# A change to a kernel

A Trainium2 kernel in Tile. Each change is traced through the code before it is run; then its result is given, and at the end why.

## The inputs

From the reference program:

~~~python
D_MODEL = 1024
BATCH = 1
SEQ = 2048
DEPTH = 2
DEC_BATCH = 1
DEC_SEQ = 64
PAST_LEN = 256
CHUNK = 64
HEAD_DIM = 64
N_HEADS_A = 16
N_KV_A = 2
WINDOW_A = 128
PAST_CHUNKS_A = WINDOW_A // CHUNK
N_HEADS_B = 16
PAST_CHUNKS_B = 8
REL_CLIP_B = 128
T5_BUCKETS = 32
T5_MAX_DIST = 128
WIDTH_A = N_HEADS_A * HEAD_DIM
WIDTH_B = N_HEADS_B * HEAD_DIM
IN_A = 2 * WIDTH_A + 2 * N_KV_A * HEAD_DIM
IN_B = 2 * WIDTH_B + 2 * N_HEADS_B * HEAD_DIM
EPS = 1e-6
NEG_INF = -1e30
kernel_name = 'hybrid_streaming_swa_sink_chunkband_step'
_drawn_inputs = setup_inputs
def setup_inputs(seed: int = 0) -> dict:
    key = jax.random.key(seed)
    ks = jax.random.split(key, 20)
    f32 = jnp.float32
    la = min(WINDOW_A, PAST_LEN)
    lb = min(PAST_CHUNKS_B * CHUNK, PAST_LEN)
    nrm = lambda k, shape, s=1.0: (jax.random.normal(k, shape, f32) * s).astype(f32)
    return {
        'x_prompt': nrm(ks[0], (BATCH, SEQ, D_MODEL)),
        'x_sample': nrm(ks[1], (DEC_BATCH, DEC_SEQ, D_MODEL)),
        'cache_k_a': nrm(ks[2], (DEC_BATCH, la, N_KV_A, HEAD_DIM)),
        'cache_v_a': nrm(ks[3], (DEC_BATCH, la, N_KV_A, HEAD_DIM)),
        'cache_k_b': nrm(ks[4], (DEC_BATCH, lb, N_HEADS_B, HEAD_DIM)),
        'cache_v_b': nrm(ks[5], (DEC_BATCH, lb, N_HEADS_B, HEAD_DIM)),
        't5_table': nrm(ks[6], (T5_BUCKETS, N_HEADS_A), 0.3),
        'norm_a': 1.0 + nrm(ks[7], (D_MODEL,), 0.02),
        'w_in_a': nrm(ks[8], (D_MODEL, IN_A), D_MODEL ** -0.5),
        'q_norm_a': 1.0 + nrm(ks[9], (HEAD_DIM,), 0.02),
        'k_norm_a': 1.0 + nrm(ks[10], (HEAD_DIM,), 0.02),
        'sinks_a': nrm(ks[11], (N_HEADS_A,), 0.5),
        'w_out_a': nrm(ks[12], (WIDTH_A, D_MODEL), WIDTH_A ** -0.5),
        'norm_b': 1.0 + nrm(ks[13], (D_MODEL,), 0.02),
        'w_in_b': nrm(ks[14], (D_MODEL, IN_B), D_MODEL ** -0.5),
        'q_norm_b': 1.0 + nrm(ks[15], (HEAD_DIM,), 0.02),
        'k_norm_b': 1.0 + nrm(ks[16], (HEAD_DIM,), 0.02),
        'rel_bias_b': nrm(ks[17], (N_HEADS_B, 2 * REL_CLIP_B + 1), 0.3),
        'w_out_b': nrm(ks[18], (WIDTH_B, D_MODEL), WIDTH_B ** -0.5),
    }
def setup_inputs(seed=0):
    import zlib
    import numpy as np
    out = dict(_drawn_inputs(seed))
    spreads = {}
    factors = {'t5_table': 2.804,
     'norm_a': 2.834,
     'q_norm_a': 8.0,
     'sinks_a': 64.0,
     'norm_b': 2.726,
     'q_norm_b': 8.0,
     'rel_bias_b': 4.377}
    for name, (base, spread) in spreads.items():
        noise = np.random.default_rng([zlib.crc32(name.encode()), seed]).standard_normal(out[name].shape)
        drawn = base * np.exp(spread * noise) if base else spread * noise
        out[name] = __import__('jax').numpy.asarray(drawn.astype(out[name].dtype))
    for name, factor in factors.items():
        out[name] = (out[name] * factor).astype(out[name].dtype)
    return out
~~~

## The kernel

This version passes the check below. Parts that the changes do not touch are left out, as marked.

~~~python
import math
from contextlib import ExitStack
import concourse.bass as bass
import concourse.tile as tile
from concourse import mybir
from concourse.masks import make_identity
from concourse._compat import with_exitstack
F32 = mybir.dt.float32
F32R = mybir.dt.float32r
F16 = mybir.dt.float16
I32 = mybir.dt.int32
AF = mybir.ActivationFunctionType
ALU = mybir.AluOpType
AX = mybir.AxisListType
P = 128
D = 1024
KC = 8
SEQ = 2048
TS = 64
TOK = SEQ + TS
UT = 256
NU = SEQ // UT
NT = SEQ // P
NO = 8
OT = TOK // NO
HD = 64
CA = 128
CB = 256
# ... lines 29 to 31 left out
WB = 3
XB = 4
XN = 7
EARLY = 3
MORE = 4.7
WN = 12
AVG_A = 5.02
AL, AP_ = 0.7, 4
BL, BP_ = 1.8, 4
FR = 0.6
KEEP = [1, 1] + [0] * (NU - 1)
PACE_B = 2.45
PACE_S = 2.9
# ... lines 45 to 50 stand in the diff
    tc: tile.TileContext,
    x0: bass.AP,
    x0_rows: bass.AP,
    w_kv_a: bass.AP,
    w_qg_a: bass.AP,
    w_o_a: bass.AP,
    w_in_b: bass.AP,
    w_o_b: bass.AP,
    norms: bass.AP,
    qk_gain: bass.AP,
    k_gain_row: bass.AP,
    sinks: bass.AP,
    t5_table: bass.AP,
    t5_onehot: bass.AP,
    rel_rev: bass.AP,
# ... lines 66 to 80 left out
):
    nc = tc.nc
    cp = ctx.enter_context(tc.tile_pool(name="cp", bufs=1))
    sb = ctx.enter_context(tc.tile_pool(name="sb", bufs=2))
    pp = ctx.enter_context(tc.tile_pool(name="pp", bufs=2, space=bass.MemoryType.PSUM))
    dr = ctx.enter_context(tc.tile_pool(name="dr", bufs=1, space=bass.MemoryType.DRAM))
    uid = [0]
    def const(shape, name, dt=F32):
        return cp.tile(shape, dt, tag=name, name=name)
    def t(tag, shape, bufs=2, dt=F32):
        uid[0] += 1
        return sb.tile(shape, dt, tag=tag, name=f"{tag}_{uid[0]}", bufs=bufs)
    def psum(tag, cols, bufs, pool=None):
        uid[0] += 1
        return (pool or pp).tile([P, cols], F32, tag=tag, name=f"{tag}_{uid[0]}", bufs=bufs)
    scores_pool = [None]
    psum_a = psum_b = lambda tag, cols, bufs: psum(tag, cols, bufs, scores_pool[0])
    load = nc.sync.dma_start
    store = nc.sync.dma_start
# ... lines 100 to 116 left out
    held = {}
# ... lines 118 to 132 left out
    S_W, C_B, G_B = (lambda h, i=i: scl[:, h, i : i + 1] for i in range(3))
# ... lines 134 to 142 left out
    def scan(i=None):
        if pending:
            j, raw = pending.pop()
# ... lines 146 to 149 left out
        if i is not None:
            raw = t("scan", [P, 512], 2)
            dst = raw if i < 80 else raw.rearrange("p (e c) -> p e c", e=2)
            behind(load(dst, scan_source(i)).ins, held["last"])
            pending.append((i, raw))
    def times(dst, a, c):
        nc.vector.tensor_scalar(dst, a, c, 1.0, op0=ALU.mult, op1=ALU.mult)
# ... lines 157 to 175 left out
    def everywhere(h, o):
        ps = psum("tp", 512, 1)
        nc.tensor.matmul(ps[:, 0:3], ones[0:1, 0:1].to_broadcast([1, P]), o, start=True, stop=True)
        nc.vector.tensor_copy(scl[:, h], ps[:, 0:3])
    def input_top(h):
        mv = most[:, 8 * h : 8 * h + 8]
        nc.vector.tensor_tensor(mv, mv, gain[:, 1, :], op=ALU.mult)
        largest(h, 8 * h, 8 * h + 8)
    def input_across(h):
        across(h, h + 1)
        e, r, o = row[:, 16:17], row[:, 17:18], row[:, 20:23]
# ... lines 187 to 193 stand in the diff
    def output_top():
        largest(8, 64, 80)
        largest(9, 80, 84)
    def output_across():
        across(8, 10)
        nc.vector.tensor_reduce(row[:, 10:11], row[:, 0:8], axis=AX.X, op=ALU.max)
        nc.vector.scalar_tensor_tensor(
            row[:, 9:10], row[:, 10:11], float(D), row[:, 9:10], op0=ALU.mult, op1=ALU.max
# ... lines 202 to 204 left out
        times(o[:, 0:1], r[:, 0:1], WB_)
        nc.vector.scalar_tensor_tensor(
            o[:, 1:2], r[:, 1:2], 8.0, r[:, 2:3], op0=ALU.mult, op1=ALU.mult
# ... lines 208 to 214 left out
    def scale_work(hp, u, e):
        at = 2 * u + e
# ... lines 217 to 278 left out
        load(near, bass.AP(tensor=src.tensor, offset=src.offset, ap=[[VL - 1, P], [1, 256]]))
# ... lines 280 to 293 left out
        load(b, bass.AP(tensor=src.tensor, offset=src.offset, ap=[[VL - 1, P], [P * VL, 4], [1, 256]]))
# ... lines 295 to 297 left out
    def copy_caches(i):
        dst, src, n = (
# ... lines 300 to 306 left out
    og = [dr.tile([P, KC, TOK], F32, tag=n, name=n) for n in ("oga", "ogb")]
# ... lines 308 to 313 left out
    class Background:
        def __init__(self):
            self.queue, self.anchors, self.cost, self.lazy = [], {}, 0.0, False
        def put(self, cost, fn, urgent=False, lazy=False, weights=False):
# ... lines 318 to 327 left out
        def anchor(self, *instructions):
            for r in instructions:
                self.anchors[r.ins.engine] = r.ins
# ... lines 331 to 347 left out
        def drain(self, budget, most=KC):
# ... lines 349 to 356 left out
        def share(self, least, parts, few):
            left = sum(it.weights for it in self.queue)
            self.drain(max(least, self.cost / parts), 1 if left <= few else 2)
    bg = Background()
    def load_weights(g, *specs, scale=None):
        dt = F32R if scale is None else F16
        chunks, raws = [], []
        for src, C in specs:
            J = 512 // C
            for c in range(KC // J):
                chunks.append((src[c // 2, :, J * (c % 2) : J * (c % 2 + 1), :], C, J, J * c))
        spare = 3 if len(specs) > 1 else 0
        def fetch():
# ... lines 370 to 376 stand in the diff
                rv = raw.rearrange("p (k c) -> p k c", k=J)
                held["w"] = load(rv, src).ins
                raws.append(rv)
        def split(i, w):
# ... lines 381 to 388 stand in the diff
                elif g is None:
                    nc.scalar.copy(wh, rv)
                    nc.vector.tensor_tensor(wl, rv, wh.bitcast(F32), op=ALU.subtract)
                else:
                    for j in range(J):
                        s = (gain[:, 0], scale)[g][:, k0 + j : k0 + j + 1]
                        r = nc.scalar.activation(wh[:, j, :], rv[:, j, :], AF.Identity, scale=s)
                        if C == 256:
                            held["wh"] = r.ins
                        nc.vector.scalar_tensor_tensor(
                            wl[:, j, :], rv[:, j, :], s, wide(wh[:, j, :]),
                            op0=ALU.mult, op1=ALU.subtract,
                        )
                fetch()
            return fn
        ws, todo = [], []
        for i, (_, C, J, k0) in enumerate(chunks):
# ... lines 406 to 418 left out
    def weights_of(w, k):
        wt, j = w[k]
        bg.run(wt.item)
        return wt.h[:, j, :], wt.l[:, j, :]
    def parts_of(xx, T, joint):
        if joint:
            return xx[:, : 4 * T].rearrange("p (k s) -> p k s", k=2), None
        v = xx[:, : 4 * T].rearrange("p (e k s) -> p e k s", e=2, k=2)
        return v[:, 0], v[:, 1]
    def load_act(
        src, o, T, squares=False, joint=False, lead=None, cache=None, cached=False, dt=F32R,
        rows=None, scale=None,
    ):
        x = Item()
        x.parts, x.items, x.squares, x.sum = [], [], [], []
# ... lines 434 to 439 stand in the diff
                held["last"] = load(wide(xx[:, : 4 * T]), kept(c)).ins
                x.parts.append(parts_of(xx, T, joint))
            return x
        def fetch():
            c = len(raws)
            if c < 4:
                raw = t("xraw", [P, 2 * OT], XB)
                rv = raw[:, : 2 * T].rearrange("p (k s) -> p k s", k=2)
                held["last"] = load(rv, src[:, 2 * c : 2 * c + 2, o : o + T]).ins
                raws.append(rv)
        def split(c):
            def fn():
# ... lines 452 to 458 stand in the diff
                    cast = nc.scalar.activation(hi, rv, AF.Identity, scale=scale)
                    nc.vector.scalar_tensor_tensor(lo, rv, scale, hi, op0=ALU.mult, op1=ALU.subtract)
                else:
                    if rows is not None:
                        (nc.vector, nc.gpsimd)[c % 2].tensor_tensor(
                            rv, rv, rows[:, :T].unsqueeze(1).to_broadcast([P, 2, T]), op=ALU.mult
                        )
                    cast = nc.scalar.copy(hi, rv)
                    nc.gpsimd.tensor_tensor(lo, rv, wide(hi), op=ALU.subtract)
                if not squares and "first" in held:
                    behind(cast.ins, held["square"])
                    if c:
                        behind(cast.ins, held["first"])
# ... lines 472 to 479 stand in the diff
        def square(c):
            def fn():
                s2 = t("res", [P, 2 * OT], 2)[:, : 2 * T].rearrange("p (k s) -> p k s", k=2)
                sq = nc.scalar.activation(s2, raws[c], AF.Square)
                if lead is not None and c > 0:
                    behind(sq.ins, held["wh"])
                held["square"] = sq.ins
                part = t("o1" if x.sum else "G", [P, 256])
                nc.vector.tensor_tensor(part[:, :T], s2[:, 0], s2[:, 1], op=ALU.add)
                if x.sum:
                    nc.vector.tensor_tensor(x.sum[0][:, :T], x.sum[0][:, :T], part[:, :T], op=ALU.add)
                else:
                    x.sum.append(part)
                fetch()
            return fn
        for _ in range(XB):
# ... lines 496 to 504 left out
    def token_scales(unit, x, ps):
# ... lines 506 to 509 left out
        _, T, tiles = unit
# ... lines 511 to 525 left out
    def token_rows(unit):
        _, T, tiles = unit
        ps = psum("tp", 512, 1)
        for i, (tt, _, _) in enumerate(tiles):
# ... lines 530 to 533 left out
        rows = t("rows", [P, UT], 1)
        nc.vector.tensor_scalar(rows[:, :T], ps[:, :T], HB, 1.0, op0=ALU.mult, op1=ALU.mult)
        return rows
    def row_scales(unit):
        _, T, tiles = unit
        w = len(tiles)
        tt = tiles[0][0]
        acc = t("ms", [P, 8])
        for i, (_, t0, n) in enumerate(tiles):
            r0 = (tt + i) * P
            for h in range(2):
                raw = t("xraw", [P, 2 * OT], XB)
# ... lines 546 to 556 left out
    def project(tile_, xc, w, C, res, ps=None):
        tt, t0, n = tile_
        ps = ps or psum("pj", 512, 2)
        for k in range(KC):
            wh, wl = weights_of(w, k)
# ... lines 562 to 576 left out
    def evacuate(layer, tt, n, ps, C, G, b=None):
# ... lines 578 to 588 left out
        for dst, src in pieces:
# ... lines 590 to 612 left out
    def evacuate_sample(hp, ps, g):
        a = t("pa", [P, 384], 4)
        lo, hi = halves
# ... lines 616 to 620 left out
        low = t("res", [P, 2 * OT], 2)[lo, 0:512]
        nc.scalar.activation(low, ps[hi], AF.Identity, scale=sc[hi])
# ... lines 623 to 630 left out
    def head_norm(n, src, spread=True):
# ... lines 632 to 652 left out
        def scale():
            fv = f[0][:n, :H]
            sv = src.rearrange("p (h d) -> p h d", d=HD)
            nc.vector.tensor_tensor(sv, sv, fv.unsqueeze(2).to_broadcast([n, H, HD]), op=ALU.mult)
        return [bg.put(0.15 * H, squares, True), bg.put(0.1 * H, scale, True)]
    def gate(n, g):
        def fn():
            W = g.shape[1]
            e = t("sq", [P, 256], 2)
            nc.scalar.activation(e[:n, :W], g, AF.Tanh, scale=0.5)
            nc.vector.scalar_tensor_tensor(g, e[:n, :W], 1.0, g, op0=ALU.add, op1=ALU.mult)
        return [bg.put(0.3, fn)]
    def split_v(n, src, vt):
        sv = src.rearrange("p (h d) -> p h d", d=HD)
        nc.scalar.copy(vt[:n, :, 0:HD], sv)
        nc.gpsimd.tensor_tensor(vt[:n, :, HD:P], sv, vt[:n, :, 0:HD].bitcast(F32), op=ALU.subtract)
    def store_kv(layer, rows, kn, v, kdst, vdst):
# ... lines 670 to 677 stand in the diff
    VT = t("values", [P, NT, 2, P], 1, F32R)
    KSA = const([P, CB + TS], "KSA", F32R)
    KSB = const([P, CB + TS], "KSB", F32R)
    VS = const([P, 3, 2, P], "VS", F32R)
    def split_to(dst_hi, dst_lo, src, scale=None):
        if scale is None:
            a = nc.scalar.copy(dst_hi, src)
            b = nc.vector.tensor_tensor(dst_lo, src, wide(dst_hi), op=ALU.subtract)
        else:
            a = nc.scalar.activation(dst_hi, src, AF.Identity, scale=scale)
            b = nc.vector.scalar_tensor_tensor(
# ... lines 689 to 694 stand in the diff
        load(raw[:, :C], ktsrc)
        if both:
            split_to(KSA[0:64, 0:C], KSA[64:128, 0:C], raw[0:64, :C])
            split_to(KSB[64:128, 0:C], KSB[0:64, 0:C], raw[64:128, :C])
        else:
            load(r2[0:64, :C], ktsrc[64:128, :])
            split_to(KSA[0:64, 0:C], KSA[64:128, 0:C], raw[0:64, :C])
            split_to(KSB[0:64, 0:C], KSB[64:128, 0:C], r2[0:64, :C])
        rvv = rv[:, : C].rearrange("p (c h d) -> p c h d", h=2, d=HD)
        load(rvv, vsrc)
        nt = C // P
        for c in range(nt):
            split_to(VS[:, c, :, 0:HD], VS[:, c, :, HD:P], rvv[:, c])
    def transpose(out, in_):
        n = in_.shape[0]
        nc.tensor.transpose(out, in_, ident[:n, :n])
# ... lines 711 to 713 left out
    turn = [0]
# ... lines 715 to 723 left out
    class Filler:
# ... lines 725 to 727 left out
        def add(self, prefetch, weights, gen, early=True):
# ... lines 729 to 731 left out
        def step(self):
            if self.gen is None:
# ... lines 734 to 741 left out
                if self.n + 1 < len(self.jobs):
                    nxt = self.jobs[self.n + 1]
# ... lines 744 to 746 left out
                if self.n + EARLY < len(self.jobs):
                    nxt = self.jobs[self.n + EARLY]
# ... lines 749 to 756 left out
            if not self.attending:
                bg.drain(FR * c)
# ... lines 759 to 763 left out
    finished = {}
    def layer_a():
# ... lines 766 to 768 left out
        def add_unit(qd, place, unit):
            u, T, tiles = unit
# ... lines 771 to 776 left out
            def prefetch():
# ... lines 778 to 780 left out
                cache = None if qd < KEEP[u] else xs[0]
# ... lines 782 to 796 left out
            def take_kv(it, ps):
                tt, t0, n = it.tile
                last = u == NU
# ... lines 800 to 807 left out
            def take_qg(it, ps):
                tt, t0, n = it.tile
# ... lines 810 to 812 left out
            def both(gens):
# ... lines 814 to 885 left out
        def keys(it):
            for q in it.knorm:
                bg.run(q)
            tt, t0, n = it.tile
            tp = psum_a("sa", 512, 4)[:, :n]
# ... lines 891 to 903 left out
        def turned(it, done):
            tp = psum("tp", 512, 1)
# ... lines 906 to 944 left out
        def scores(it):
# ... lines 946 to 949 left out
            tt, t0, n = it.tile
# ... lines 951 to 956 left out
            K = (KA, KB)[kv]
            if u == NU:
                K = (KSA, KSB)[kv]
                k0, nk, b0 = 0, CA + TS, 0
                it.vts = [(VS[:, 0, kv], P), (VS[:TS, 1, kv], TS)]
            elif tt == 0:
                k0, nk, b0 = 0, P, P
                it.vts = [(VT[:, 0, kv], P)]
            else:
                k0, nk, b0 = (tt - 1) * P, 2 * P, 0
# ... lines 967 to 969 left out
            for h in range(4):
                if h % 2 == 0:
                    S = psum_a("sa", 512, 4)
# ... lines 973 to 978 left out
            for j in range(2):
                p = t("p", [P, 640], 3)
                pv = p.rearrange("p (h k) -> p h k", h=2)
# ... lines 982 to 1003 left out
        def values(it):
            qd = it.qd
            tt, t0, n = it.tile
            ph = t("ph", [P, 5, 256], 2, F32R)
            pl = t("pl", [P, 5, 256], 2, F32R)
            hi, lo = [], []
            for c, (vt, kn) in enumerate(it.vts):
                PT = psum_a("sa", 512, 4)
                for h in range(4):
                    transpose(PT[:kn, h * n : (h + 1) * n], it.pe[h // 2][:n, h % 2, c * P : c * P + kn])
                hi.append(ph[:kn, 2 * c : 2 * c + 2, :].rearrange("p a b -> p (a b)")[:, : 4 * n])
                lo.append(pl[:kn, 2 * c : 2 * c + 2, :].rearrange("p a b -> p (a b)")[:, : 4 * n])
                bg.anchor(*split_to(hi[c], lo[c], PT[:kn, : 4 * n]))
            it.hi, it.lo = hi, lo
        def outputs(it):
            qd = it.qd
            tt, t0, n = it.tile
            hi, lo = it.hi, it.lo
            O = psum("o", 512, 1)
# ... lines 1023 to 1058 left out
                    outputs(items[i - 1])
                filler.to(end)
                assert i + 3 >= N or items[i + 3].ready
        return pipeline
    def gate_t(GT, n, scale=0.5):
        J = GT.shape[1]
        gt = t("gt", [P, 256], 1)
# ... lines 1066 to 1072 stand in the diff
        for hh, rows in enumerate(halves):
            nc.scalar.copy(o1v[rows], Ov[64:128, :, hh, :])
# ... lines 1075 to 1081 stand in the diff
        st.w, st.x, st.bias, st.emit = {}, {}, {}, {}
        def add_unit(hp, unit):
            u, T, tiles = unit
            it = Item()
            it.hp, it.unit, it.ready = hp, unit, False
            its.append(it)
            last = u == NU
            cols = slice(2 * hp * HD, (2 * hp + 2) * HD)
            def prefetch():
                for j in range(NO):
                    assert finished["x1", j] == 2 or j * OT >= u * UT + T
                rows = None if hp else token_rows(unit)
                st.x[hp, u] = x = load_act(
                    x1, u * UT, T, False, T == TS, None, xs[1], hp > 0, F16, rows
                )
                return x
            def weights(*m):
                if hp not in st.emit:
                    (st.w[hp],), _, st.emit[hp] = load_weights(1, (w_in_b[hp], 512), scale=gsb[:, hp])
                st.emit[hp](*m)
            def gen():
                xc = st.x.pop((hp, u))
# ... lines 1104 to 1110 stand in the diff
                    if last:
                        pr, sums = evacuate_sample(hp, out[0], it.gate[:, e])
                        it.prs.append(pr)
                        v, kn = pr[:n, 256:384], pr[n:, 0:128]
                        it.todo += [sums] + head_norm(P, pr[:, 0:128]) + gate(P, it.gate[:, e, 0:HD])
                        it.todo.append(
                            store_kv(1, slice(n, P), kn, v, kb_s[192:256, cols], vb_s[192:256, cols])
# ... lines 1118 to 1121 left out
                    pr = evacuate_b(hp, tt, out[0], it.gate[:, e])
                    it.prs.append(pr)
# ... lines 1124 to 1138 left out
        for hp in range(8):
            for unit in order:
                add_unit(hp, unit)
        def queries(it):
            for q in it.todo:
                bg.run(q)
            u, T, tiles = it.unit
# ... lines 1146 to 1148 left out
            tp = psum("tp", 512, 1)
            if u == NU:
                transpose(tp[:, 0:P], it.prs[0][:, 0:P])
                kd = [a[:, CB : CB + TS] for a in (KSA, KSB)]
                q1, q2 = ([QS[:, 2 * e + hh, hh * T : hh * T + T] for hh in range(2)] for e in range(2))
            else:
                for pr, (tt, t0, n) in zip(it.prs, tiles):
                    for j in range(2):
                        transpose(tp[:, j * T + t0 : j * T + t0 + n], pr[:n, j * P : (j + 1) * P])
                it.q1 = t("q1", [P, 2, UT], 2, F32R)
                it.q2 = low_queries().rearrange("p (h s) -> p h s", h=2)
                kd = [a[:, u * UT : (u + 1) * UT] for a in (KA, KB)]
                q1, q2 = ([q[:, hh] for hh in range(2)] for q in (it.q1, it.q2))
            qt = [tp[r, 0:T] for r in halves]
            kt = [tp[r, T : 2 * T] for r in halves]
# ... lines 1164 to 1172 stand in the diff
                        q2[hh][rows], qt[hh], qsc[rows, 1:2], q1[hh][rows].bitcast(F32),
                        op0=ALU.mult, op1=ALU.subtract,
                    )
                    nc.vector.scalar_tensor_tensor(
                        kd[hh][halves[1 - hh]], kt[hh], gk[rows], kd[hh][rows].bitcast(F32),
                        op0=ALU.mult, op1=ALU.subtract,
                    )
                    if it in its[-2:]:
                        nc.scalar.activation(
                            q1[hh][halves[1 - hh]], qt[hh], AF.Identity, scale=qsc[rows, 1:2]
                        )
                return fn
            it.todo = [bg.put(1.0, low(hh, rows), True) for hh, rows in enumerate(halves)]
        def scores(it, i, h):
            u, T, tiles = it.unit
            hp = it.hp
            if hp not in st.bias:
                st.bias[hp] = [bias_tile(1, 2 * hp + e) for e in range(2)]
            tt, t0, n = tiles[i]
            if i == 0 and h == 0:
                for q in it.todo:
                    bg.run(q)
# ... lines 1195 to 1201 stand in the diff
                n, nk, o, w = P, CB + TS, 0, 1
                nc.gpsimd.memset(p[:, nk : 3 * P], 0.0)
                for e in range(4):
                    nc.tensor.matmul(
                        S[:, :nk], QS[:, 2 * (e % 2) + e // 2], (KSA, KSB)[e // 2], start=e == 0, stop=e == 3
                    )
                soft = [(r, st.bias[hp][e][r, b0 : b0 + nk], 0) for e, (r, b0) in enumerate(zip(halves, (256, 320)))]
            else:
                kt0 = max(tt - 4, 0)
                K, k0, nk, w = (KA, KB)[h], kt0 * P, (tt - kt0 + 1) * P, 4
                near, b0 = max(nk - 256, 0), 640 - nk
                o = 512 - near
                for c0, c1 in ((0, near), (near, nk)):
                    if c0 == c1:
                        continue
                    kk = K[:, k0 + c0 : k0 + c1]
                    dst = S[:n, o + c0 : o + c1]
                    nc.tensor.matmul(dst, it.q1[:, h, t0 : t0 + n], kk, start=True, stop=False)
                    nc.tensor.matmul(dst, it.q2[:, h, t0 : t0 + n], kk, start=False, stop=True)
                soft = [(slice(0, n), st.bias[hp][h][:, b0 : b0 + nk], 2 * i + h)]
            for r, b, c in soft:
                mi = nc.vector.tensor_tensor_reduce(
# ... lines 1224 to 1234 stand in the diff
                if u == NU:
                    nc.gpsimd.tensor_tensor(
                        G[:, 0:HD], it.gate[:, 0, 0:HD], it.sm[:, 0:1].to_broadcast([P, HD]), op=ALU.mult
                    )
                    return
                for e in range(len(tiles)):
                    nc.gpsimd.tensor_tensor(
                        G[:n, e * P : (e + 1) * P].rearrange("p (h d) -> p h d", d=HD),
                        it.gate[:n, e].rearrange("p (h d) -> p h d", d=HD),
# ... lines 1244 to 1279 stand in the diff
                vs = VS[:, c].rearrange("p h d -> p (h d)")
                nc.tensor.matmul(O[:, 0:256], it.ph[0][:, c, 0:P], vs, start=c == 0, stop=False)
                nc.tensor.matmul(O[:, 0:256], it.pl[0][:, c, 0:P], vs, start=False, stop=c == 2)
            it.o = o = t("o1", [P, 256])[:, 0:HD]
            for hh, r in enumerate(halves):
                nc.scalar.copy(o[r], O[r, hh * P : hh * P + HD])
            for hh, r in enumerate(halves):
                nc.vector.tensor_tensor(o[r], O[r, hh * P + HD : (hh + 1) * P], o[r], op=ALU.add)
            nc.gpsimd.tensor_tensor(o, it.G[:, 0:HD], o, op=ALU.mult)
        def sample_turned(it):
            tp = psum("o", 512, 1)
            transpose(tp[0:HD, 0:P], it.o)
            o = t("o1", [P, 256])[:, 0:TS]
            for hh, r in enumerate(halves):
                nc.scalar.activation(o[r], tp[0:HD, hh * TS : (hh + 1) * TS], AF.Identity, scale=0.5)
            store(og[1][:, it.hp, SEQ:TOK], o)
            finished[1, NU] = finished.get((1, NU), 0) + 1
# ... lines 1297 to 1339 stand in the diff
            for q in Q2:
# ... lines 1341 to 1349 stand in the diff
                c0 = filler.done
                end, near = c0 + (2 * PACE_S if sample else 4 * PACE_B), 1e9
                if x + 2 < len(its):
                    near = its[x + 2].mark
                    if its[x + 1].unit[0] == NU or its[x + 2].unit[0] == NU:
                        near += MORE
                    end = max(its[x + 2].mark, min(end, its[x + 3].mark - 1.0 if x + 3 < len(its) else end))
                def goal(s):
                    filler.to(c0 + min((end - c0) * s / (2 * len(heads)), (near - c0) * s / NS))
                for y, (i, h) in enumerate(heads):
# ... lines 1360 to 1389 stand in the diff
        if "sums" not in held:
            held["sums"] = t("row", [P, VL], 2)
        assert b <= 6 * P or "scored" in held
        if b <= cut:
            c = (a + 4 * P) % cut
            return BT[:, c : c + b - a]
        return held["sums"][:, a - cut : b - cut]
    def sum_squares(first, o, rv):
        s2 = t("p", [P, 640], 3)[:, : 2 * OT].rearrange("p (k s) -> p k s", k=2)
        nc.scalar.activation(s2, rv, AF.Square)
        ends = sorted({o, o + OT} | {x for x in (cut - 4 * P, cut) if o < x < o + OT})
        for a, b in zip(ends, ends[1:]):
            dst, x = sums(a, b), s2[:, :, a - o : b - o]
            nc.vector.tensor_tensor(dst, x[:, 0] if first else dst, x[:, 1], op=ALU.add)
            if not first:
                nc.vector.tensor_tensor(dst, dst, x[:, 0], op=ALU.add)
    def block_scales(o):
        tiles = [tt for tt in range(NT) if o < (tt + 1) * P <= o + OT]
# ... lines 1408 to 1411 left out
    def output_jobs(layer, half, xin, xout):
# ... lines 1413 to 1424 left out
        def add_unit(j):
# ... lines 1426 to 1434 left out
            def gen():
                oc = st.x.pop(j)
                w = st.w
                for m in range(4):
# ... lines 1439 to 1442 left out
                    for k in range(KC):
                        oh, ol = (a[:, k % 2, :] for a in oc.parts[k // 2])
                        wh, wl = (a[:, m * P : (m + 1) * P] for a in weights_of(w, k))
# ... lines 1446 to 1476 left out
    with tc.manual_schedule(engines={mybir.EngineType.PE}):
# ... lines 1478 to 1483 left out
        with tc.tile_pool(name="pa", bufs=4, space=bass.MemoryType.PSUM) as scores_pool[0]:
            attend_a()
        with tc.tile_pool(name="pb", bufs=2, space=bass.MemoryType.PSUM) as scores_pool[0]:
# ... lines 1487 to 1510 left out
def kernel(**inputs):
# ... lines 1512 to 1523 left out
    ins = {}
# ... lines 1525 to 1575 left out
    for name, arr in ins.items():
        arr = np.ascontiguousarray(arr)
        arrays[f"in_{name}_dram"] = arr
        args.append(
            nc.dram_tensor(f"in_{name}_dram", arr.shape, _mybir.dt.from_np(arr.dtype), kind="ExternalInput").ap()
        )
    for i, shape in enumerate(_OUTS):
        args.append(nc.dram_tensor(f"out_{i}_dram", shape, _mybir.dt.float32, kind="ExternalOutput").ap())
# ... lines 1584 to 1591 left out
~~~

## The check

Each version is built for the chip and then run in the instruction-level simulator with its race detector on. The run must end, and the outputs must be finite and agree with the reference within bounds. A version can fail by a data race, a semaphore race, a deadlock, NaN or inf, wrong values, a read of memory that it has not written, or a refusal by the build. The simulator fills memory that was never written with NaN and refuses most reads of bytes that still belong to an earlier tile. Tile gives a tile its slot at its first write; tiles of one tag take their slots in the order in which the code first writes them, while other ready work may be reordered; a deadlock over slots is found when the kernel is built.

## Change 1, to the kernel above

~~~diff
--- before.py
+++ after.py
@@ -45,6 +45,8 @@
 QY = 1
 NS = 4
 HB, WB_, PB, VB = 2.0 ** 10, 2.0 ** 14, 2.0 ** 14, 16.0
+LAG = 3
+HALF = 5 * 2 * P
 @with_exitstack
 def hybrid_encoder_kernel(
     ctx: ExitStack,
@@ -187,7 +189,7 @@
         powers(row[:, h : h + 1], e, r)
         times(o[:, 0:1], r, WB_)
         times(o[:, 1:2], e, 1 / (HB * WB_))
-        times(o[:, 2:3], e, 0.5 / (VB * PB))
+        times(o[:, 2:3], e, 0.5 / VB)
     def input_scales(h):
         everywhere(h, row[:, 20:23])
         nc.vector.tensor_scalar(gsb[:, h], gain[:, 1, :], S_W(h), 1.0, op0=ALU.mult, op1=ALU.mult)
@@ -370,7 +372,9 @@
             c = len(raws)
             if c < len(chunks):
                 src, C, J, _ = chunks[c]
-                if spare and c % 2 and c > WB:
+                if scale is not None:
+                    raw = t("wl", [P, 512], WN)
+                elif spare and c % 2 and c > WB:
                     raw = t("p", [P, 640], 3)[:, :512]
                 else:
                     raw = t("wraw", [P, 512], WB)
@@ -381,8 +385,12 @@
             def fn():
                 _, C, J, k0 = chunks[i]
                 rv = raws[i]
-                w.h = wh = t("wh", [P, J, C], WN, dt)
-                w.l = wl = t("wl", [P, J, C], WN, dt)
+                if scale is None:
+                    wh, wl = (t(x, [P, J, C], WN, dt) for x in ("wh", "wl"))
+                else:
+                    both = t("wh", [P, 2, C], WN, dt)
+                    wh, wl = both[:, 0:1], both[:, 1:2]
+                w.h, w.l = wh, wl
                 if g is None and scale is not None:
                     nc.scalar.activation(wh, rv, AF.Identity, scale=scale)
                     nc.vector.scalar_tensor_tensor(wl, rv, scale, wh, op0=ALU.mult, op1=ALU.subtract)
@@ -434,6 +442,20 @@
         raws = []
         def kept(c):
             return cache[:, o * 2 * KC + 4 * c * T : o * 2 * KC + 4 * (c + 1) * T]
+        def place(c):
+            if dt == F32R:
+                return t("xx", [P, 4 * OT], XN, dt)
+            if c % 2 == 0:
+                x.pair = t("xx", [P, 8 * OT], XN, dt)
+            return x.pair[:, 4 * T * (c % 2) : 4 * T * (c % 2 + 1)]
+        if cached and dt == F16:
+            for c in (0, 2):
+                xx = t("xx", [P, 8 * OT], XN, dt)
+                held["last"] = load(
+                    xx[:, : 8 * T], cache[:, o * 2 * KC + 4 * c * T : o * 2 * KC + 4 * (c + 2) * T]
+                ).ins
+                x.parts += [parts_of(xx[:, 4 * T * e : 4 * T * (e + 1)], T, joint) for e in range(2)]
+            return x
         if cached:
             for c in range(4):
                 xx = t("xx", [P, 4 * OT], XN, dt)
@@ -452,7 +474,7 @@
                 if len(raws) <= c:
                     bg.run(x.squares[c - XB])
                 rv = raws[c]
-                xx = t("xx", [P, 4 * OT], XN, dt)
+                xx = place(c)
                 xh, xl = parts = parts_of(xx, T, joint)
                 hi, lo = (xh[:, :, :T], xh[:, :, T:]) if joint else (xh, xl)
                 if scale is not None:
@@ -472,8 +494,13 @@
                     if c == 3:
                         held.pop("first")
                 x.parts.append(parts)
-                if cache is not None:
+                if cache is not None and dt == F32R:
                     store(kept(c), wide(xx[:, : 4 * T]))
+                elif cache is not None and c % 2:
+                    store(
+                        cache[:, o * 2 * KC + 4 * (c - 1) * T : o * 2 * KC + 4 * (c + 1) * T],
+                        x.pair[:, : 8 * T],
+                    )
                 if not squares:
                     fetch()
             return fn
@@ -670,8 +697,11 @@
         def fn():
             ko = t("ko", [P, 2 * HD], 1)
             nc.gpsimd.tensor_tensor(ko[rows], kn, kgr[rows, layer, :], op=ALU.mult)
-            store(kdst, ko[rows])
-            store(vdst, v)
+            if layer:
+                held["later"].append(lambda: (store(kdst, ko[rows]), store(vdst, v)))
+            else:
+                store(kdst, ko[rows])
+                store(vdst, v)
         return bg.put(0.1, fn)
     KA = const([P, SEQ], "KA", F32R)
     KB = const([P, SEQ], "KB", F32R)
@@ -689,6 +719,8 @@
                 dst_lo, src, scale, wide(dst_hi), op0=ALU.mult, op1=ALU.subtract
             )
         return a, b
+    def split_at(x, c):
+        return x[:, :c], x[:, c:]
     def load_cache(ktsrc, vsrc, C, both):
         st = t("res", [P, 2 * OT], 2)
         raw, r2, rv = st[:, 0:256], st[:, 128:256], st[:, 256:512]
@@ -1066,7 +1098,8 @@
         gtv = gt[:, : J * n].rearrange("p (j s) -> p j s", j=J)
         nc.scalar.activation(gtv, GT, AF.Identity, scale=scale)
         return gtv
-    def finish_pairs(Ov, gtv, n, dst):
+    held["later"] = []
+    def finish_pairs(Ov, gtv, n, dst, later=False):
         J = gtv.shape[1]
         o1 = t("o1", [P, 256])
         o1v = o1[:, : J * n].rearrange("p (j s) -> p j s", j=J)
@@ -1075,7 +1108,10 @@
         for hh, rows in enumerate(halves):
             nc.vector.tensor_tensor(o1v[rows], Ov[0:64, :, hh, :], o1v[rows], op=ALU.add)
         nc.gpsimd.tensor_tensor(o1v, gtv, o1v, op=ALU.mult)
-        store(dst, o1v)
+        if later:
+            held["later"].append(lambda: store(dst, o1v))
+        else:
+            store(dst, o1v)
     def layer_b():
         its = []
         st = Item()
@@ -1104,7 +1140,11 @@
                 it.prs, it.todo = [], []
                 it.gate = t("pb", [P, 2, P], 5)
                 if "VH" not in held:
-                    held["VH"] = t("values", [P, NT, 2, P], 1, F16)
+                    held["VH"], held["two"] = (
+                        x.rearrange("p (a b c) -> p a b c", b=2, c=P)
+                        for x in split_at(t("values", [P, 4 * NT * P], 1, F16), 2 * NT * P)
+                    )
+                    held["turn"] = 0
                 for e, (tt, t0, n) in enumerate(tiles):
                     out = []
                     c = yield from project((tt, t0, n), xc, st.w[hp], 512, out)
@@ -1164,9 +1204,11 @@
             for hh, rows in enumerate(halves):
                 nc.scalar.activation(q1[hh][rows], qt[hh], AF.Identity, scale=qsc[rows, 1:2])
                 nc.scalar.activation(kd[hh][rows], kt[hh], AF.Identity, scale=gk[rows])
-            if it not in its[-2:]:
+            def copies():
                 for hh, rows in enumerate(halves):
                     load(q1[hh][halves[1 - hh]].bitcast(F32), q1[hh][rows].bitcast(F32))
+            if it not in its[-2:]:
+                held["later"].append(copies)
             def low(hh, rows):
                 def fn():
                     nc.vector.scalar_tensor_tensor(
@@ -1195,7 +1237,6 @@
                 it.sm = t("sm", [P, 4], 3)
                 it.nm = t("nm", [P, 4], 3)
                 it.p, it.ph, it.pl = {}, {}, {}
-                it.base = 0 if u == NU else max(tt - 4, 0)
             S = psum_b("sb", 1024, 2)
             it.p[i, h] = p = t("p", [P, 640], 3)
             if u == NU:
@@ -1224,11 +1265,18 @@
                     out=p[r, :nk], in0=S[r, o : o + nk], in1=b,
                     op0=ALU.add, op1=ALU.min, scale=1.0, scalar=3e38, accum_out=it.nm[r, c : c + 1],
                 )
+            if u != NU:
+                nc.vector.tensor_scalar(
+                    it.nm[:, c : c + 1], it.nm[:, c : c + 1], math.log(PB), 1.0,
+                    op0=ALU.add, op1=ALU.mult,
+                )
             ex = nc.scalar.activation(
                 p[:n, :nk], p[:n, :nk], AF.Exp,
                 scale=-1.0, bias=it.nm[:n, c : c + 1], accum_out=it.sm[:n, c : c + 1],
             )
             bg.anchor(mi, ex)
+            if u != NU:
+                parts(it, i, h, p, nk // P)
             if c == w - 1:
                 nc.vector.reciprocal(it.sm[:n, :w], it.sm[:n, :w])
                 it.G = G = t("G", [P, 256])
@@ -1244,36 +1292,38 @@
                         it.sm[:n, 2 * e : 2 * e + 2].unsqueeze(2).to_broadcast([n, 2, HD]),
                         op=ALU.mult,
                     )
-        def values(it, i, h, short):
-            u, T, tiles = it.unit
-            tt, t0, n = tiles[i]
+        def parts(it, i, h, p, m):
+            held["turn"] = r = (held["turn"] + 1) % 3
+            it.two = it.two if i or h else {}
+            it.two[i, h] = two = held["two"][:, 5 * r : 5 * r + m]
+            pv = p.rearrange("p (c q) -> p c q", q=P)[:, :m]
+            hi = nc.scalar.copy(two[:, :, 0, :], pv)
+            lo = nc.gpsimd.tensor_tensor(two[:, :, 1, :], pv, two[:, :, 0, :], op=ALU.subtract)
+            bg.anchor(hi, lo)
+        def turn_p(it, i, h):
             if i == 0:
-                it.ph[h], it.pl[h] = (
-                    t(x, [P, 5, 256], 2, F32R if u == NU else F16) for x in ("ph", "pl")
-                )
-            if u == NU:
-                n, m, kb = P, 3, 0
-            else:
-                kt0 = max(tt - 4, 0)
-                m, kb = tt - kt0 + 1, kt0 - it.base
+                it.ph[h] = t(("ph", "pl")[h], [P, 2 * HALF], 2, F16)
+            two = it.two[i, h].rearrange("p c l q -> p (c l q)")
+            m = two.shape[1]
+            nc.sync.dma_start_transpose(
+                it.ph[h][:, HALF * i : HALF * i + m].rearrange("p (c q) -> p c q", q=P), two
+            )
+        def sample_values(it):
+            it.ph[0], it.pl[0] = ph, pl = [t(x, [P, 5, 256], 2, F32R) for x in ("ph", "pl")]
             PT = psum_b("sb", 1024, 2)
             PTv = PT.rearrange("p (c x) -> p c x", x=P)
-            for c in range(m):
-                transpose(PTv[:, (kb + c) % 5, :n], it.p[i, h][:n, c * P : (c + 1) * P])
-                if short:
-                    short.pop(0)()
-            while short:
-                short.pop(0)()
-            bg.anchor(*split_to(
-                it.ph[h][:, :m, t0 : t0 + n], it.pl[h][:, :m, t0 : t0 + n], PTv[:, :m, :n],
-                None if u == NU else PB,
-            ))
+            for c in range(3):
+                transpose(PTv[:, c, :], it.p[0, 0][:, c * P : (c + 1) * P])
+            bg.anchor(*split_to(ph[:, :3, 0:P], pl[:, :3, 0:P], PTv[:, :3, :]))
         def then(it, i, h):
             if it.unit[0] == NU:
-                return [([], lambda: sample_outputs(it)), ([], lambda: sample_turned(it))]
+                return [
+                    (1, lambda: sample_values(it)), (2, lambda: sample_outputs(it)), (3, lambda: sample_turned(it)),
+                ]
+            todo = [(1, lambda: turn_p(it, i, h))]
             if i == len(it.unit[2]) - 1:
-                return [products(it, h)]
-            return []
+                todo.append((LAG, lambda: products(it, h)))
+            return todo
         def sample_outputs(it):
             O = psum("o", 512, 1)
             for c in range(3):
@@ -1297,43 +1347,48 @@
         def products(it, h):
             u, T, tiles = it.unit
             ta, tb = tiles[0][0], tiles[1][0]
-            VH = held["VH"]
-            full = [(VH[:, kt, h], kt - it.base, 0, UT) for kt in range(max(tb - 4, 0), ta + 1)]
-            short = [(VH[:, ta - 4, h], ta - 4 - it.base, 0, P)] if ta >= 4 else []
-            short.append((VH[:, tb, h], (tb - it.base) % 5, P, UT))
-            last = len(full) - 1
-            def product(x, low, start=False, stop=False):
-                vt, c, q0, q1_ = x
-                p = (it.ph, it.pl)[low][h]
-                nc.tensor.matmul(it.O[:, h * T + q0 : h * T + q1_], vt, p[:, c, q0:q1_], start=start, stop=stop)
-            def begin():
-                if h == 0:
-                    it.O = psum("o", 512, 1)
-                product(full[0], 0, start=True)
-                product(short[0], 0)
-            def rest():
-                if h == 1:
-                    n = tiles[0][2]
-                    GT = psum("tp", 512, 1)
-                    for e, (_, t0, _) in enumerate(tiles):
-                        transpose(GT[:, t0 : t0 + n], it.G[:n, e * P : (e + 1) * P])
-                    gt = gate_t(GT[:, :T].rearrange("p (j s) -> p j s", j=1), T, G_B(it.hp))
-                for y, x in enumerate(full):
-                    if y:
-                        product(x, 0)
-                    product(x, 1, stop=y == last)
-                if h == 1:
-                    finish_pairs(
-                        it.O[:, : 2 * T].rearrange("p (j e s) -> p j e s", j=1, e=2),
-                        gt,
-                        T,
-                        og[1][:, it.hp : it.hp + 1, u * UT : u * UT + T],
+            ka, kb = max(ta - 4, 0), max(tb - 4, 0)
+            if h == 0:
+                it.O = psum("o", 512, 1)
+            def moving(kt, low):
+                if kt > ta:
+                    return it.ph[h][:, HALF + 2 * P * (kt - kb) + P * low :][:, :P], P, UT
+                c = it.ph[h][:, 2 * P * (kt - ka) + P * low :][:, :P]
+                if kt < kb:
+                    return c, 0, P
+                return (
+                    bass.AP(
+                        tensor=c.tensor, offset=c.offset,
+                        ap=[c.ap[0], [HALF - 2 * P * (kb - ka), 2], c.ap[-1]],
+                    ),
+                    0, UT,
+                )
+            for kt in [kb] + [k for k in range(ka, tb + 1) if k != kb]:
+                for low in range(2):
+                    x, q0, q1_ = moving(kt, low)
+                    nc.tensor.matmul(
+                        it.O[:, h * T + q0 : h * T + q1_], held["VH"][:, kt, h], x,
+                        start=kt == kb and not low, stop=kt == tb and low == 1,
                     )
-                    finished[1, u] = finished.get((1, u), 0) + 1
-            between = [begin]
-            for x in short:
-                between += [lambda x=x, low=low: product(x, low) for low in range(2) if (x, low) != (short[0], 0)]
-            return between, rest
+            if h == 0:
+                return
+            n = tiles[0][2]
+            GT = psum_b("sb", 1024, 2)
+            for e, (_, t0, _) in enumerate(tiles):
+                transpose(GT[:, t0 : t0 + n], it.G[:n, e * P : (e + 1) * P])
+            gt = gate_t(GT[:, :T].rearrange("p (j s) -> p j s", j=1), T, G_B(it.hp))
+            finish_pairs(
+                it.O[:, : 2 * T].rearrange("p (j e s) -> p j e s", j=1, e=2),
+                gt,
+                T,
+                og[1][:, it.hp : it.hp + 1, u * UT : u * UT + T],
+                True,
+            )
+            finished[1, u] = finished.get((1, u), 0) + 1
+        def flush():
+            later, held["later"] = held["later"], []
+            for fn in later:
+                fn()
         def pipeline():
             filler.attending = False
             bg.lazy = True
@@ -1341,9 +1396,16 @@
                 zero(q[0:64, 256:512])
             filler.to(its[1].mark - 5.12)
             queries(its[0])
+            flush()
             filler.to(its[1].mark)
             filler.attending = True
-            prev, todo = None, []
+            todo, step = [], 0
+            def due(at):
+                flush()
+                now = [fn for d, fn in todo if d <= at]
+                todo[:] = [(d, fn) for d, fn in todo if d > at]
+                for fn in now:
+                    fn()
             for x, it in enumerate(its):
                 sample = it.unit[0] == NU
                 heads = [(0, 0)] if sample else [(i, h) for h in range(2) for i in range(2)]
@@ -1360,30 +1422,24 @@
                     scores(it, i, h)
                     bg.share(BL, BP_, KC)
                     goal(2 * y + 1)
-                    short, nxt = todo.pop(0) if todo else ([], None)
-                    if prev is not None:
-                        values(*prev, short)
-                        bg.share(BL, BP_, KC)
-                        todo += then(*prev)
-                    prev = it, i, h
-                    if nxt is not None:
-                        nxt()
+                    due(step)
+                    bg.share(BL, BP_, KC)
+                    todo += [(step + d, fn) for d, fn in then(it, i, h)]
+                    step += 1
                     if sample and x + 1 < len(its):
                         queries(its[x + 1])
+                        flush()
                         near = 1e9
                     goal(2 * y + 2)
                     if not sample and y == QY and x + 1 < len(its):
                         queries(its[x + 1])
                         near = 1e9
                 assert x + 2 >= len(its) or its[x + 2].ready
-            values(*prev, [])
-            todo += then(*prev)
             while todo:
                 filler.to(filler.done + 2.6)
-                short, nxt = todo.pop(0)
-                for fn in short:
-                    fn()
-                nxt()
+                due(step)
+                step += 1
+            due(step)
         return pipeline
     cut = 15 * P
     def sums(a, b):
~~~

### Trace

1. Hunks in order.
 - Constants `LAG = 3` and `HALF = 1280`.
 - `G_B` loses its factor 1/PB.
 - `fetch`: scaled weights load their raw into tag "wl".
 - `split`: fp16 high and low share one "wh" tile [P,2,C].
 - `load_act`: `place` puts two fp16 chunks in one "xx" tile [P,8*OT]; the cached load and the store move pairs.
 - `store_kv` layer 1, the q1 `copies` and `finish_pairs` push their DMAs to `held["later"]`.
 - "values" becomes [P,8192] F16, cut into VH and `two`.
 - `scores` adds log(PB) to nm and calls `parts`.
 - PE transposes of p become `dma_start_transpose` into "ph"/"pl" [P,2560] F16.
 - `products` is rewritten; GT moves from PSUM tag "tp" to "sb".
 - `pipeline` uses due steps.

2. Scale. Formerly p ≤ 1 was split with scale PB, and sm was a plain sum. Now the bias is nm + log(PB), so p ≤ 2^14 and sm = PB·sum. O carries PB·VB as before, and G carries 1/(PB·sum), so `0.5 / VB` replaces `0.5 / (VB * PB)`. 16384 fits fp16. The sample skips both the log and `parts`; `sample_turned` keeps its own 0.5. The sum comes from the same exp through `accum_out`, so the factors cancel.

3. Do the shared tiles fit their slots? "values": 4·16·128·2 = 16384 B, as VT at 16·2·128·4 = 16384 B. "xx": 2112·2 = 4224 B, as 1056·4. "wh": 2·512·2 = 2048 B, as 512·4. "ph": 2560·2 = 5120 B, as 5·256·4. "wl" raw: 2048 B. No slot grows.

4. Weights. With C = 512, J = 1, so `both[:, 0:1]` is [P,1,512], and `weights_of` reads index j = 0. Layer B passes 512 on a printed line; output jobs slice four blocks of 128, again 512. Can raws in "wl" starve the low tiles? Scaled weights no longer allocate low tiles there, so twelve slots serve raws beside at most eight F32R chunks. The number of initial fetches is left out; nothing printed closes a cycle.

5. Activations. Chunk 0 makes `x.pair` and takes columns 0..4T; chunk 1 takes 4T..8T and stores 8T at offset 4·(c-1)·T. The cached load reads chunks 0 and 2 with the same offsets and splits at 4T. For T = 256, 8T = 2048 ≤ 2112. Layout agrees. The dtype of `xs[1]` is on a line left out.

6. The `two` ring. `split_at` gives 4096 elements to each half; viewed as [16,2,128], slots 5r..5r+m for r = 0..2 reach at most 15. Head step s writes r; `turn_p` is due at s+1; the same r is rewritten at s+3, traced after the read, so tracking makes the write wait. `it.two` resets only at (0,0). `parts` reads `p[:, :m]`, with nk = 128m written by the exp. The operands lie in SBUF, legal for ScalarE and GpSimd.

7. The transpose. Source [128, m·256] of fp16, destination [128, 2m, 128] in SBUF. The Trainium skill (DMA: Bandwidth & Descriptors) asks for HWDGE, two bytes, an SBUF destination and partitions in sixteens; sync meets this. It also warns of two transposing streams corrupting each other; every printed DMA transpose is on sync, so one stream exists. Offsets are multiples of 256 B within the tile.

8. `products` indices. First unit: ta = 0, tb = 1, ka = kb = 0. kt = 0 reads offset 0 and, with step 1280, offset 1280: tile tb's chunk 0. kt = 1 > ta reads 1280+256 over columns 128..255. Middle unit ta = 6, tb = 7: ka = 2, kb = 3; kt = 3 starts at 256 with step 1280−256 = 1024, giving 1280, chunk 0 of the second half. kt = 2 < kb covers 0..127 only; kt = 7 reads 1280+4·256 = 2304, with low ending at 2560. Last unit ta = 14 gives the same differences. All blocks were written by the two `turn_p` calls, due before the product.

9. PSUM bits. The first matmul is kt = kb, full 256 columns, start; later short ones add on set bits. h = 1's start clears the whole bank's bits, but h = 0 finished earlier in PE order and its data stays. The stop falls on a matmul covering half the columns; the PSUM page of the Trainium skill says `last_mm` has no observable effect. The moving operand is [128,2,128] against a flat 256-column output: 256 elements each, in the same order, with the partition from dim 0.

10. Order of "o" and "sb". Let the last head of x be step k: h = 0 products at k+1, h = 1 at k+3. A sample at k+1 has values at k+2, outputs at k+3 and turned at k+4. At k+3, `todo` order runs products first, so O's last products are traced before the matmuls of a later holder, which waits for O. The next unit's product opens O at k+6. "sb" slots are freed by ScalarE or VectorE work that needs no later PE instruction. G is written at k, read at k+3, and two buffers suffice. For ph[0], products at 4x+4 precede the next `turn_p` at 4x+5.

11. Deferred DMAs. Are `copies` traced before the scores that read q1? `queries(its[x+1])` at y = 1 is followed by the flush in `due` at y = 2; the sample and first-unit paths call `flush()` directly. "ko" has one buffer: could two `store_kv` functions before a flush block? The second write waits for the first store, which depends only on ko's first write, so no cycle. For "o1", at k+3 only `sample_outputs` adds a second tile, and the next `due` flushes first.

12. `finished[1, u]` is raised before the og store is traced. A filler load of that unit between them would miss the dependency. Between products and the next flush, `goal` runs filler work. Where output jobs of layer B are queued and what they assert is left out, so the exposure is only possible. At the end, `due(step)` after the loop flushes the last store.

13. VH overwrite. Products lag three steps, under one unit of four. Writers of the next head pair run a few units ahead, touching low kt (u = 2 writes 4, 5) while u = 7 reads 10..15. This assumes an ascending `order`, which is left out.

14. Weighing. No printed line yields a certain fault. The riskiest access is the two-half moving operand built by `bass.AP`, closed by the step `HALF - 2 * P * (kb - ka)`; next is the early `finished` mark. A pass is expected, with doubt about the builder's view of that operand and the deferred og store.

Verdict before the run: it passes the check (chance of passing: 70 in 100).

### Result

The version passed the check. It also gave the right result on a Trainium2 chip.

## Why change 1 passed

A near version read memory that it had not written, or went out of bounds:

~~~text
RuntimeError: Attempt to read data for sbuf tensor q1_2395_11822 (id: 1834) accessed memory that's potentially conflicting with
  - q1_1989_9054 (line 94, id: 1530)
~~~

From that version to this one:

~~~diff
--- before.py
+++ after.py
@@ -1386,4 +1386,8 @@
             )
             finished[1, u] = finished.get((1, u), 0) + 1
+        def flush():
+            later, held["later"] = held["later"], []
+            for fn in later:
+                fn()
         def pipeline():
             filler.attending = False
@@ -1393,11 +1397,10 @@
             filler.to(its[1].mark - 5.12)
             queries(its[0])
+            flush()
             filler.to(its[1].mark)
             filler.attending = True
             todo, step = [], 0
             def due(at):
-                later, held["later"] = held["later"], []
-                for fn in later:
-                    fn()
+                flush()
                 now = [fn for d, fn in todo if d <= at]
                 todo[:] = [(d, fn) for d, fn in todo if d > at]
@@ -1426,4 +1429,5 @@
                     if sample and x + 1 < len(its):
                         queries(its[x + 1])
+                        flush()
                         near = 1e9
                     goal(2 * y + 2)
~~~

The change most easily breaks at `q1`. `queries` writes only `q1[hh][rows]`; outside `its[-2:]` the opposite half is filled by `copies`, now queued in `held["later"]`. The score matmul reads `it.q1[:, h, t0 : t0 + n]`, all 128 partitions, so the copies must be traced before `scores`.

`due` flushes only after `scores` in each step. For an ordinary unit `queries(its[x + 1])` runs at y = 1, and the flush at y = 2 comes before the next unit's scores. Two calls lack such a later step: `queries(its[0])` before the loop, and `queries(its[x + 1])` in a sample's only step. There `flush()` right after `queries` keeps it right.

The near version had neither direct flush; its first `due` came after the scores. The matmul then read half a tile whose bytes still belonged to an older tile of tag "q1", as the message says: `q1_2395_11822` conflicting with `q1_1989_9054`. The message does not say which site; at `queries(its[0])` no printed line makes an older "q1" tile, so there it would have to come from lines left out. The deciding rule, no read of bytes still held by an earlier tile, is the checker's, shown by the message. In the kernel before the change `load(q1[hh][halves[1 - hh]]...)` stood directly in `queries`, which protected it. The near version on a chip: not run.

The trace in hindsight. Step 11 decided it: it asked whether `copies` are traced before the scores, and closed each of the three paths with its own flush. Step 14 ranked the `bass.AP` moving operand as riskiest instead; step 8's offsets (0 to 1280, 256 to 1280, end at 2560) recount correctly, and the pass settles the builder's acceptance of it. Steps 4 ("at most eight F32R chunks"), 12 and 13 rested on left-out lines. The early `finished[1, u]` mark of step 12 still stands in the passing version; that run and the correct chip result showed no harm from it.

To carry over. When DMAs that fill part of a tile are moved into a deferred list, check on every path, the first item and one-step items included, that the list is flushed in code order before the first full read of that tile.
